# A change to a kernel

A Trainium2 kernel in Tile for eight cores. Each change is traced through the code before it is run; then its result is given, and at the end why.

## The inputs

From the reference program:

~~~python
D_MODEL = 1024
BATCH = 1
SEQ = 256
DEPTH = 2
GRID_W = 64
CTX_LEN = 256
FNET_GROUPS = 4
FNET_CH = 64
D_FNET = FNET_GROUPS * FNET_CH
MLA_HEADS = 6
MLA_Q_RANK = 256
MLA_KV_RANK = 128
MLA_NOPE = 64
MLA_ROPE = 32
MLA_QK = MLA_NOPE + MLA_ROPE
MLA_V = 64
SWA_HEADS = 6
SWA_KV_HEADS = 2
SWA_HEAD_DIM = 64
WINDOW = 128
BLOCK = 128
Q_BLOCK = 128
D_MIX = D_FNET + MLA_HEADS * MLA_V + SWA_HEADS * SWA_HEAD_DIM
IN_SIZES = (D_FNET, MLA_Q_RANK, MLA_KV_RANK, MLA_ROPE,
            SWA_HEADS * SWA_HEAD_DIM, SWA_KV_HEADS * SWA_HEAD_DIM, SWA_KV_HEADS * SWA_HEAD_DIM)
D_IN = sum(IN_SIZES)
IN_SPLITS = tuple(int(v) for v in np.cumsum(IN_SIZES)[:-1])
N_EXPERTS = 16
N_EXPERT_GROUPS = 4
EXPERTS_PER_GROUP = N_EXPERTS // N_EXPERT_GROUPS
TOP_K = 2
D_EXPERT = 512
ROPE_THETA = 10000.0
EPS = 1e-6
kernel_name = "hybrid_dit_fnet_mla_swa_moe"
~~~

The reference program's inputs, by name, type and shape, before any split over the cores:

~~~text
x: bfloat16 [1, 256, 1024]
c: bfloat16 [1, 1024]
ctx: bfloat16 [1, 256, 1024]
c_ctx: bfloat16 [1024]
ada_w: bfloat16 [2, 1024, 6144]
ada_b: bfloat16 [2, 6144]
norm1_g: bfloat16 [2, 1024]
norm2_g: bfloat16 [2, 1024]
w_in: bfloat16 [2, 1024, 1312]
fnet_w: bfloat16 [2, 4, 64, 64]
mla_cq_g: bfloat16 [2, 256]
mla_ckv_g: bfloat16 [2, 128]
mla_w_uq: bfloat16 [2, 256, 576]
mla_w_uk: bfloat16 [2, 128, 384]
mla_w_uv: bfloat16 [2, 128, 384]
mla_q_g: bfloat16 [2, 96]
mla_k_g: bfloat16 [2, 96]
swa_q_g: bfloat16 [2, 64]
swa_k_g: bfloat16 [2, 64]
swa_sink: bfloat16 [2, 6]
w_out: bfloat16 [2, 1024, 1024]
router_w: bfloat16 [1024, 16]
router_b: bfloat16 [16]
exp_w_gate: bfloat16 [2, 16, 1024, 512]
exp_w_up: bfloat16 [2, 16, 1024, 512]
exp_w_down: bfloat16 [2, 16, 512, 1024]
~~~

## The kernel

This version passes the check below. Parts that the changes do not touch are left out, as marked.

~~~python
import numpy as np
import ml_dtypes
import concourse.bass as bass
from concourse import mybir
F32 = mybir.dt.float32
BF = mybir.dt.bfloat16
FH = mybir.dt.float16
AF = mybir.ActivationFunctionType
OP = mybir.AluOpType
AX = mybir.AxisListType
G8 = [list(range(8))]
EPS = 1e-6
# ... lines 13 to 25 left out
CB_ID, CB_ONE, CB_US, CB_M16, CB_IOTA, CB_EB, CB_EC, CB_M32, CB_QK, CB_Q, CB_END = (
    0, 128, 256, 384, 400, 528, 656, 784, 848, 976, 1104)
CF_INVN, CF_INVE, CF_EPS, CF_END = 0, 1, 2, 3
def _consts():
    cb = np.zeros((128, CB_END), np.float64)
    pb = np.zeros((8, 128, 768), np.float64)
    cb[:, CB_ID:CB_ID + 128] = np.eye(128)
    cb[:, CB_ONE:CB_ONE + 128] = 1.0
    cb[:, CB_US:CB_US + 128] = np.triu(np.ones((128, 128)), 1)
# ... lines 35 to 41 stand in the diff
            if j >= 2:
                cb[q, CB_EB + 32 * j + q] = 3e25
            cb[q, CB_EC + 32 * j + q] = 3e25
    i = np.arange(64)
    cc = np.cos(2 * np.pi * np.outer(i, i) / 64) / 8.0
    ss = -np.sin(2 * np.pi * np.outer(i, i) / 64) / 8.0
    for g in range(2):
        pb[:, 64 * g:64 * g + 64, 512 + 64 * g:576 + 64 * g] = cc
        pb[:, 64 * g:64 * g + 64, 640 + 64 * g:704 + 64 * g] = ss
    cb[0, CB_QK:CB_QK + 64] = 0.125
    cb[1, CB_QK + 64:CB_QK + 128] = 1.0
    cb[0, CB_Q:CB_Q + 128] = 0.125
    pf = np.zeros((8, 128, 192), np.float32)
    part = np.arange(128)
    R, p = part // 16, part % 16
    for core in range(8):
        n = 32 * core + np.arange(32)
        for b in range(4):
            m = 32 * R + 16 * (b % 2) + p
# ... lines 61 to 63 left out
        for b in range(2):
            kpos = 32 * R + 16 * b + p
            dist = np.abs(kpos[None, :] - n[:, None])
            pb[core, :32, 256 + 128 * b:256 + 128 * (b + 1)] = np.where(dist <= 128, 0.0, -32768.0)
        def table(d):
# ... lines 69 to 73 left out
            co, si = np.cos(ang), np.sin(ang)
# ... lines 75 to 78 left out
            return co, si * sg
        for d, o in ((32, 0), (64, 64)):
            co, si = table(d)
            for half in range(2):
                r = 64 * half
                pf[core, r:r + 32, o:o + d] = co
                pf[core, r:r + 32, o + d:o + 2 * d] = si
                pf[core, r + 32:r + 64, o:o + d] = 1.0
        pf[core, 0:64, 0:64] *= 8 * 96 ** -0.5
    bf = ml_dtypes.bfloat16
    hd = {1: [None, None, 0, 3], 2: [1, 4, 2, 5]}
    sh = np.zeros((7, 256), np.float64)
    for t in (1, 2):
        for j in range(4):
            h = hd[t][j]
            sh[6 if h is None else h, 128 * (t - 1) + 32 * j:128 * (t - 1) + 32 * j + 32] = 1.0
    return (cb.astype(bf), pb.reshape(1024, 768).astype(np.float16), pf.reshape(1024, 192), sh.astype(bf))
def kernel(tc, ins, outs):
    nc = tc.nc
    V, A, T, P, S = nc.vector, nc.scalar, nc.tensor, nc.gpsimd, nc.sync
# ... lines 99 to 104 left out
    with ExitStack() as es:
        cp = es.enter_context(tc.sbuf_pool(name="const", bufs=1))
        wp = es.enter_context(tc.sbuf_pool(name="wts", bufs=1))
        ap_ = es.enter_context(tc.sbuf_pool(name="act", bufs=1))
        ep = es.enter_context(tc.sbuf_pool(name="exw", bufs=6))
        tp = es.enter_context(tc.sbuf_pool(name="tmp", bufs=1))
        ps1 = es.enter_context(tc.psum_pool(name="ps1", bufs=6))
# ... lines 112 to 114 left out
        def b1(name, dt=F32):
            return ps1.tile([128, 512 if dt == F32 else 1024], dt, name=name, tag="b1")
        def b2(name):
            return ps2.tile([128, 1024], F32, name=name, tag="b2")
# ... lines 119 to 123 left out
        S.dma_start(out=cc_raw[:, 0:1], in_=ins["c"].rearrange("a (p o) -> (a p) o", o=1))
        S.dma_start(out=cc_raw[:, 1:2], in_=ins["c_ctx"].rearrange("(p o) -> p o", o=1))
# ... lines 126 to 128 left out
        cb = cp.tile([128, CB_END], BF, name="cb")
        cf = cp.tile([128, CF_END], F32, name="cf")
        vecs = cp.tile([128, 128], BF, name="vecs")
        vec2 = cp.tile([6, 128], BF, name="vec2")
        A.dma_start(out=xin[0:32, :], in_=ins["x"][0])
        A.dma_start(out=xin[32:64, :], in_=ins["ctx"][0])
        A.dma_start(out=cb[:, 0:256], in_=cb_d[:, 0:256])
# ... lines 136 to 145 left out
        kt = ap_.tile([128, 448], FH, name="kt")
# ... lines 147 to 149 left out
        def cbs(o, n=128, p=128):
            return cb[0:p, o:o + n]
        ident = cbs(CB_ID)
        idh = cp.tile([128, 128], FH, name="idh")
        ones = cbs(CB_ONE)
        win, wout, wuq, wuk, wuv, wg, wu, wd = {}, {}, {}, {}, {}, {}, {}, {}
        inflight = []
        gate = []
        zz = cp.tile([128, 256], FH, name="zz")
        V.memset(zz[:], 0.0)
        def warm(n):
            d = b1("warm_ps")
            for _ in range(n):
                T.matmul(d[:, 0:256], lhsT=zz[:, 0:128], rhs=zz[:], start=True, stop=True)
# ... lines 164 to 172 left out
        def load_win(l):
            win[l] = wp.tile([128, 8, 1312], BF, name="win%d" % l, tag="win")
            for i in range(8):
                wload(win[l][:, i], ins["w_in"][l, 128 * i:128 * i + 128])
        def load_mla(l):
            wuq[l] = wp.tile([128, 2, 576], BF, name="wuq%d" % l, tag="wuq")
            wload(wuq[l][:], ins["mla_w_uq"][l].rearrange("(c p) f -> p c f", p=128))
            wuk[l] = wp.tile([128, 384], BF, name="wuk%d" % l, tag="wuk")
# ... lines 181 to 183 left out
        def load_wout(l):
            wout[l] = wp.tile([128, 8, 1024], BF, name="wout%d" % l, tag="wout")
            src = ins["w_out"][l, 0:640].rearrange("(c p) f -> p c f", p=128)
            for i, n in ((0, 2), (2, 2), (4, 1)):
                wload(wout[l][:, i:i + n], src[:, i:i + n])
            for h in range(2):
                wload(wout[l][64 * h:64 * h + 64, 5:8], ins["w_out"][l, 640 + 192 * h:832 + 192 * h].rearrange("(i p) f -> p i f", p=64))
        EXP = [(0, "exp_w_gate", 8), (0, "exp_w_up", 8), (1, "exp_w_gate", 8), (1, "exp_w_up", 8), (0, "exp_w_down", 4), (1, "exp_w_down", 4)]
        def load_exp(l, which=range(6)):
            for k in which:
                e, nm, n = EXP[k]
                t = {"exp_w_gate": wg, "exp_w_up": wu, "exp_w_down": wd}[nm]
                t[l, e] = ep.tile([128, n, 4096 // n], BF, name="%s%d%d" % (nm, l, e), tag="ew")
                src = ins[nm][l, e].rearrange("(c p) f -> p c f", p=128)
                for i in range(4):
                    wload(t[l, e][:, i * n // 4:(i + 1) * n // 4], src[:, i * n // 4:(i + 1) * n // 4])
        def load_ada(part, l, a, b, tag):
            adaw[part] = wp.tile([128, b - a], BF, name="adaw%d" % part, tag=tag)
            for o in range(0, b - a, 1024):
                wload(adaw[part][:, o:o + 1024], ins["ada_w"][l, :, a + o:a + o + 1024])
        col = {}
        def phase(bufs, n):
            if "ctx" in col:
                col["ctx"].__exit__(None, None, None)
            col["ctx"] = tc.collective(replica_groups=G8, shared_outs=[b_[:] for b_ in bufs], sems=n)
            col["cc"] = col["ctx"].__enter__()
            col["i"] = 0
        def ag(dst, src, pat, mode="repeat"):
            cc = col["cc"]
            recv = cc.sems[col["i"]]
            col["i"] += 1
            inc = cc.remote_dma_broadcast_einops(dst, src, remote_sem=recv, sizes=({"p": 16} if "(R p)" in pat else None), **{mode: pat})
            cc.wait_inc(recv, inc, acquire=[dst])
        def attn_bufs(l):
            UA[l] = ap_.tile([128, 4, 256], FH, name="UA%d" % l, tag="UA")
            VA[l] = ap_.tile([128, 4, 512], FH, name="VA%d" % l, tag="big2")
# ... lines 220 to 223 left out
        UA, VA, KA, ade = {}, {}, {}, {}
# ... lines 225 to 228 left out
        P.dma_start(out=vecs[0:96, :], in_=ins["ada_b"].rearrange("l (r f) -> (l r) f", f=128))
        P.dma_start(out=vecs[96:112, :], in_=ins["norm1_g"].rearrange("l (r f) -> (l r) f", f=128))
        P.dma_start(out=vecs[112:128, :], in_=ins["norm2_g"].rearrange("l (r f) -> (l r) f", f=128))
        P.dma_start(out=vec2[0:4, :], in_=ins["mla_cq_g"].rearrange("l (r f) -> (l r) f", f=128))
        P.dma_start(out=vec2[4:6, :], in_=ins["mla_ckv_g"][:, :])
# ... lines 234 to 237 left out
        pf = cp.tile([128, 192], F32, name="pf")
# ... lines 239 to 256 left out
        V.tensor_tensor(csil[:], ctmp[:], cc_raw[:], op=OP.mult)
# ... lines 258 to 261 left out
        def ada_mm(part, n, lo=0, ps=None):
            if part == 0:
                warm(14)
            if ps is None:
                ps = b1("ada_ps")
            for i in range(lo, n):
                if part == 0 and i == 8:
                    warm(4)
# ... lines 270 to 272 left out
        def ada_send(part, ps, l, v0, nv):
            n = nv * 8
            mine = ap_.tile([128, 2 * n], F32, name="ada_m%d" % part, tag="ada_m")
            cpi = V.tensor_copy(mine[:], ps[:, 0:2 * n])
            if part == 0:
                dep(inflight[2], cpi.ins, "first exchange ahead of the weights")
            ev = ade[part]
            ag(ev[:], mine[:], "R p f -> S p R f")
            return lambda: ada_fin(part, ev, l, v0, nv)
        def ada_fin(part, ev, l, v0, nv):
            n = nv * 8
            dst = mod[:, l, v0:v0 + nv].rearrange("p v c s -> p (v c) s")
            bias = vT[:, 48 * l + 8 * v0:48 * l + 8 * (v0 + nv)].unsqueeze(2).to_broadcast([128, n, 2])
            E = V
            if part == 0:
                V.tensor_reduce(dst.rearrange("p a s -> p (a s)"), ev[:].rearrange("p r f -> p f r"), axis=AX.X, op=OP.add)
            else:
                E = P
                P.tensor_tensor(ev[:, 0:4], ev[:, 0:4], ev[:, 4:8], op=OP.add)
                P.tensor_tensor(ev[:, 0:2], ev[:, 0:2], ev[:, 2:4], op=OP.add)
                P.tensor_tensor(dst.rearrange("p a s -> p (a s)"), ev[:, 0], ev[:, 1], op=OP.add)
            E.tensor_tensor(dst, dst, bias, op=OP.add)
        modA = cp.tile([128, 2, 2, 8, 2], F32, name="modA")
        fin0 = ada(0, 0, 0, 2)
        xT = cp.tile([128, 8, 64], F32, name="xT")
        xps = b1("x_ps", BF)
        for c in range(8):
            T.transpose(xps[:, 64 * c:64 * c + 64], xin[:, 128 * c:128 * c + 128], cb[0:64, 0:64])
        V.tensor_copy(xT[:].rearrange("p c t -> p (c t)"), xps[:, 0:512])
        V.tensor_copy(idh[:], ident)
# ... lines 303 to 307 left out
        T.matmul(pt[:, 128:134], lhsT=vec2[:], rhs=cb[0:6, 0:6], start=True, stop=True)
        warm(5)
        V.tensor_copy(vT[:], pt[:, 0:128])
        V.tensor_copy(v2T[:], pt[:, 128:134])
        def mod_scale(l, which):
            g = vT[:, 96 + 16 * which + 8 * l:96 + 16 * which + 8 * l + 8].unsqueeze(2).to_broadcast([128, 8, 2])
            P.tensor_scalar(modA[:, l, which], mod[:, l, 3 * which + 1], 1.0, None, op0=OP.add)
            P.tensor_tensor(modA[:, l, which], modA[:, l, which], g, op=OP.mult)
        ropeM = cp.tile([128, 2, 2, 32], F32, name="ropeM")
        ropeS = cp.tile([128, 2, 2, 4, 64], F32, name="ropeS")
        gqk = cp.tile([96, 2], F32, name="gqk")
# ... lines 319 to 321 left out
        V.memset(gqk[:], 1.0)
        def gains(l):
            E = P if l else V
            ps = b1("g_ps")
            T.matmul(ps[:, 0:160], lhsT=cb[0:2, CB_QK:CB_QK + 128], rhs=gm[:, l, :], start=True, stop=True)
            T.matmul(ps[:, 160:224], lhsT=cb[0:2, CB_Q:CB_Q + 128], rhs=gm[:, l, 96:160], start=True, stop=True)
            T.matmul(ps[0:96, 224:226], lhsT=gm[:, l, 0:96], rhs=cb[0:2, 0:2], start=True, stop=True)
            gsb = tp.tile([128, 226], F32, name="gsb")
            V.tensor_copy(gsb[:, 0:224], ps[:, 0:224])
# ... lines 331 to 348 stand in the diff
                for k in range(2):
                    T.matmul(p2[:, 128 * (2 * t + k):128 * (2 * t + k) + 128], lhsT=pb[:, 512 + 128 * k:640 + 128 * k], rhs=bd[:, l, t], start=True, stop=True)
            A.activation(bdw[:, l].rearrange("p t k e -> p (t k e)"), p2[:], AF.Copy)
        def sinks():
            p3 = b1("sk_ps")
            for t in range(2):
                T.matmul(p3[:, 2 * t:2 * t + 2], lhsT=shs[:, 128 * t:128 * t + 128], rhs=sk[:], start=True, stop=True)
            V.tensor_copy(sinkc[:].rearrange("p t l -> p (t l)"), p3[:, 0:4])
            V.tensor_scalar(nsink[:], sinkc[:], -1.0, None, op0=OP.mult)
        qzi = {0: 0, 2: 1, 1: 2, 3: 3, 5: 4, 4: 5}
        TH = [[("m", 0), ("m", 1), ("m", 2), ("m", 3)], [("m", 4), ("m", 5), ("s", 0), ("s", 3)], [("s", 1), ("s", 4), ("s", 2), ("s", 5)]]
        def norm_first(dst):
            sq = tp.tile([128, 8, 64], BF, name="sq")
            A.activation(sq[:], xT[:], AF.Square, scale=1.0 / 32)
            xa = tp.tile([128, 8, 64], F32, name="xa", tag="w0")
            V.tensor_tensor(xa[:], xT[:], vT[:, 96:104].unsqueeze(2).to_broadcast([128, 8, 64]), op=OP.mult)
# ... lines 365 to 368 left out
            warm(14)
            A.activation(r[:], ss[:, 0:64], AF.Ln, bias=cf[:, CF_EPS:CF_EPS + 1])
            A.activation(r[:], r[:], AF.Exp, scale=-0.5)
            load_tables()
            V.tensor_tensor(xa[:], xa[:], r[:].unsqueeze(1).to_broadcast([128, 8, 64]), op=OP.mult)
            fin0()
            sc = tp.tile([128, 8, 2], F32, name="sc1")
            V.tensor_scalar(sc[:], mod[:, 0, 1], 1.0, None, op0=OP.add)
            v4 = lambda t: t.rearrange("p c (s t) -> p c s t", s=2)
            for h in range(2):
                bc = lambda m: m[:, 4 * h:4 * h + 4].unsqueeze(3).to_broadcast([128, 4, 2, 32])
                V.tensor_tensor(v4(xa[:, 4 * h:4 * h + 4]), v4(xa[:, 4 * h:4 * h + 4]), bc(sc), op=OP.mult)
                V.tensor_tensor(v4(dst[:, 4 * h:4 * h + 4]), v4(xa[:, 4 * h:4 * h + 4]), bc(mod[:, 0, 0]), op=OP.add)
        def norm_mod(l, which, n, dst, mid=None):
            ns = n // 32
            sq = tp.tile([128, 8, 64], BF, name="sq")
            A.activation(sq[:, :, 0:n], xT[:, :, 0:n], AF.Square, scale=1.0 / 32)
            xa = tp.tile([128, 8, 64], F32, name="xa", tag="w0")
            v4 = lambda t: t[:, :, 0:n].rearrange("p c (s t) -> p c s t", s=ns)
            bc = lambda m: m[:, :, 0:ns].unsqueeze(3).to_broadcast([128, 8, ns, 32])
            V.tensor_tensor(v4(xa), v4(xT), bc(modA[:, l, which]), op=OP.mult)
            ss = b1("ss_ps")
            for c in range(8):
                T.matmul(ss[:, 0:n], lhsT=ones, rhs=sq[:, c, 0:n], start=(c == 0), stop=(c == 7))
            if mid:
                mid()
            r = tp.tile([128, 64], F32, name="rst")
            rh = tp.tile([128, 64], F32, name="rsh")
            A.activation(r[:, 0:n], ss[:, 0:n], AF.Ln, bias=cf[:, CF_EPS:CF_EPS + 1])
# ... lines 398 to 413 stand in the diff
            nq = 32 if last else 64
            W = win[l]
            hT = ap_.tile([128, 8, 64], FH, name="hT", tag="hT")
            if last:
                norm_mod(l, 0, 64, hT, lambda: warm(8))
            else:
                norm_first(hT)
            ckp = b1("ck_ps")
            cqp = b1("cq_ps")
            sps = b1("s_ps")
            ups = b1("u_ps")
# ... lines 425 to 431 stand in the diff
                    A.dma_start(out=pb[:], in_=pb_d[bass.ds(pids[0] * 128, 128), :])
                    A.dma_start(out=cb[:, 256:CB_QK], in_=cb_d[:, 256:CB_QK])
                T.matmul(ckp[:, 0:64], lhsT=W[:, c, CKV0:CKV0 + 128], rhs=hl, start=st, stop=sp)
                for i in range(2):
                    T.matmul(cqp[:, 64 * i:64 * i + 64], lhsT=W[:, c, CQ0 + 128 * i:CQ0 + 128 * i + 128], rhs=hl, start=(st and i == 0), stop=sp, skip_group_check=True)
                qv = W[:, c, QS0:QS0 + 384].rearrange("p (j i d) -> p i j d", j=2, i=3)
                lo = sps[0:64, 0:256].rearrange("p (i j d) -> p i j d", i=2, j=2)
                up = sps[64:128, 0:256].rearrange("p (i j d) -> p i j d", i=2, j=2)
                T.matmul(lo, lhsT=hl, rhs=qv[:, 0:2], start=st, stop=sp)
                T.matmul(up[:, 0], lhsT=hl, rhs=qv[:, 2], start=st, stop=False, skip_group_check=True)
                T.matmul(sps[64:128, 128:256], lhsT=hl, rhs=W[:, c, KS0:KS0 + 128], start=False, stop=sp, skip_group_check=True)
                T.matmul(ups[0:64, 0:256], lhsT=hl, rhs=W[:, c, U0:U0 + 256], start=st, stop=sp)
                T.matmul(ups[64:128, 0:128], lhsT=hl, rhs=W[:, c, VS0:VS0 + 128], start=st, stop=False, skip_group_check=True)
                T.matmul(ups[64:128, 128:160], lhsT=hl, rhs=W[:, c, KR0:KR0 + 32], start=False, stop=sp, skip_group_check=True)
            ckT = tp.tile([128, 64], FH, name="ckT")
            cqT = tp.tile([128, 2, 64], FH, name="cqT")
            csk = tp.tile([128, 64], BF, name="csk")
            csq = tp.tile([128, 2, 64], BF, name="csq")
            A.activation(csq[:].rearrange("p a t -> p (a t)"), cqp[:, 0:128], AF.Square)
            V.tensor_scalar(ckT[:], ckp[:, 0:64], v2T[:, 4 + l:5 + l], None, op0=OP.mult)
            A.activation(csk[:], ckp[:, 0:64], AF.Square)
            for i in range(2):
                V.tensor_scalar(cqT[:, i], cqp[:, 64 * i:64 * i + 64], v2T[:, 2 * l + i:2 * l + i + 1], None, op0=OP.mult)
# ... lines 455 to 513 stand in the diff
                T.transpose(tpm[0][0:96, 128 * h:128 * h + 128], mb[:, h], idh[:])
            for t in range(2):
                T.transpose(tps[:, 128 * t:128 * t + 128], sb[:, 2 * t:2 * t + 2].rearrange("p j d -> p (j d)"), idh[:])
            for h in range(2):
                T.transpose(tpm[1][0:96, 128 * h:128 * h + 128], mb[:, 4 + h], idh[:])
            tv = [tpm[k][0:96, 0:512 - 256 * k].rearrange("p (h r) -> p h r", r=128) for k in range(2)]
# ... lines 520 to 541 stand in the diff
                k, o = (0, o) if o < 256 else (1, o - 256)
                return KA[l][k][0:pr, :, o:o + 64].rearrange("p r (b q) -> p b r q", q=16)[:, b0:b1_]
            def qry(kind, h, t0):
                return qT[:, h, t0:t0 + 32] if kind == "m" else qz[:, qzi[h], t0:t0 + 32]
            mixT = ap_.tile([128, 8, 64], FH, name="mixT", tag="mixT")
            if not last:
                hooks["attn"]()
            fps = b1("ff_ps")
            for s_ in range(1 if last else 2):
# ... lines 551 to 555 left out
            for s_ in range(1 if last else 2):
# ... lines 557 to 562 left out
            groups = (False,) if last else (False, True)
            jobs = [(t, cq) for t in range(3) for cq in groups]
            st = {}
            def scores(k):
                t, cq = jobs[k]
                if cq and t < 2:
                    if "sc" not in st:
                        st["sc"] = b2("scc_ps")
# ... lines 571 to 575 left out
                for j, (kind, h) in enumerate(TH[t]):
                    T.matmul(s[32 * j:32 * j + 32, 0:256 if cq else 512], lhsT=qry(kind, h, 32 if cq else 0), rhs=keys(kind, h, 2 if cq else 0, 4),
                             start=True, stop=(cq or t == 0), skip_group_check=True)
                if t > 0 and cq:
                    T.matmul(s[:, 256:257], lhsT=shs[:, 128 * (t - 1):128 * t], rhs=sk[:, l:l + 1], start=True, stop=True, skip_group_check=True)
                if t > 0 and not cq:
                    T.matmul(s[:, 0:256], lhsT=cbs(CB_EB if t == 1 else CB_EC), rhs=pb[:, 256:512], start=False, stop=True, skip_group_check=True)
                st["s", k] = s
            def smA(k):
# ... lines 585 to 590 left out
                V.tensor_reduce(col(0), s[:, 0:w], axis=AX.X, op=OP.max, negate=True)
# ... lines 592 to 596 left out
                A.activation(pe[:, 0:w], s[:, 0:w], AF.Exp, bias=m, accum_out=col(2))
                if w == n and t > 0:
                    A.activation(col(3), sinkc[:, t - 1, l:l + 1], AF.Exp, bias=m)
                st["p", k] = (pe, col, n, w)
            def smB(k):
                t, cq = jobs[k]
                pe, col, n, w = st["p", k]
                if w == n and t > 0:
                    V.tensor_tensor(col(2), col(2), col(3), op=OP.add)
                V.reciprocal(col(4), col(2))
                dg = tq.tile([128, 128], FH, name="dg")
                V.tensor_scalar(dg[:], idh[:], col(4), None, op0=OP.mult)
# ... lines 609 to 626 left out
            def smV(t):
                pv = b1("pv_ps")
                for pr in range(2):
                    vo = 128 * (2 * t + pr) if 2 * t + pr < 3 else 384
                    for gi, cq in enumerate(groups):
                        bl = range(2) if cq else range(4)
                        for b in bl:
                            T.matmul(pv[:, 128 * pr + 64 * gi:128 * pr + 64 * gi + 64], lhsT=VA[l][:, b + (2 if cq else 0), vo:vo + 128],
# ... lines 635 to 643 left out
            if last:
                warm(8)
# ... lines 646 to 666 left out
            else:
                warm(6)
# ... lines 669 to 693 left out
                smC(5)
                smM(1)
                smV(2)
                smO(1)
                smM(2)
                smO(2)
            nb = 2 if last else 4
            HA = ap_.tile([128, nb, 1024], FH, name="HA%d" % l, tag="HA")
# ... lines 702 to 710 stand in the diff
                phase([HA, GA, RV, ade[2]], 6)
                a2.append(ada_mm(2, 30))
            resid(ov, l, 2, nq)
            C = 64 if last else 128
            h2 = ap_.tile([128, 8, 64], FH, name="h2", tag="hT")
            norm_mod(l, 1, nq, h2, (lambda: warm(8)) if last else (lambda: ada_mm(2, 48, 30, a2[0])))
            lg = b1("lg_ps")
            for c in range(8):
                T.matmul(lg[0:nq, 0:16], lhsT=h2[:, c, 0:nq], rhs=rw[:, c, :], start=(c == 0), stop=(c == 7))
            hps_ = [b1("hp_ps", FH) for _ in range(2)]
            h2r = ap_.tile([64, 1024], FH, name="h2r", tag="h2r")
            rt = tp.tile([64, 16, 16], F32, name="rt")
            col = lambda i, n=16: rt[0:nq, i, 0:n]
            A.activation(col(0), lg[0:nq, 0:16], AF.Exp, scale=-1.0)
            for i in range(2):
                for c in range(4):
                    T.transpose(hps_[i][0:nq, 128 * c:128 * c + 128], h2[:, 4 * i + c, 0:nq], idh[:])
                A.activation(h2r[0:nq, 512 * i:512 * i + 512], hps_[i][0:nq, 0:512], AF.Copy)
            ag(HA[:, 0:2], h2r[0:32, :], "R (b p) f -> S (R p) b f")
            V.tensor_scalar(col(0), col(0), 1.0, None, op0=OP.add)
            V.reciprocal(col(1), col(0))
            V.tensor_tensor(col(2), col(1), rb[0:nq, :], op=OP.add)
# ... lines 733 to 741 left out
            V.tensor_tensor(g4(8), g4(5), g4(6), op=OP.add)
            sel = col(11).rearrange("p (g e) -> p g e", e=4)
            V.tensor_tensor(sel, col(2).rearrange("p (g e) -> p g e", e=4), g4(6).unsqueeze(2).to_broadcast([nq, 4, 4]), op=OP.is_ge)
            V.tensor_reduce(col(9, 1), g4(8), axis=AX.X, op=OP.max)
            V.tensor_tensor(col(12), col(1), col(11), op=OP.mult)
            V.scalar_tensor_tensor(sel, g4(8).unsqueeze(2).to_broadcast([nq, 4, 4]), col(9, 1), col(12).rearrange("p (g e) -> p g e", e=4), op0=OP.is_ge, op1=OP.mult)
            V.tensor_reduce(col(13, 1), col(11), axis=AX.X, op=OP.add)
            V.reciprocal(col(13, 1), col(13, 1))
            gt = ap_.tile([64, 16], F32, name="gt", tag="gt")
            V.tensor_scalar(gt[0:nq, :], col(11), col(13, 1), None, op0=OP.mult)
            ag(GA[:], gt[0:nq, :], "R (b p) (S e) -> S (R p) b e", mode="rearrange")
            if not last:
                ag(HA[:, 2:4], h2r[32:64, :], "R (b p) f -> S (R p) b f")
            if not last:
                f2 = hooks["moe"]()
                gains(1)
                fnet(1)
                f2()
                mod_scale(1, 0)
                mod_scale(1, 1)
                warm(12)
            else:
# ... lines 764 to 770 stand in the diff
            for s_ in range(1, nb):
                T.matmul(rk[:, 2 * s_:2 * nb], lhsT=ones, rhs=mk[:, 0:2 * (nb - s_)], start=False, stop=(s_ == nb - 1), skip_group_check=True)
            V.tensor_copy(gb[:], GA[:])
            rv = tp.tile([128, 8], F32, name="rv")
            V.scalar_tensor_tensor(rv[:, 0:2 * nb], rk[:, 0:2 * nb], 1.0, mk[:], op0=OP.add, op1=OP.mult)
            yt = ap_.tile([128, nb, 1024], FH, name="yt%d" % l, tag="big1")
            def pick(o, n):
                Pm = ap_.tile([128, nb, 2, n], BF, name="Pm", tag="Pm")
                for b in range(nb):
                    for e in range(2):
                        if o:
                            V.tensor_scalar(Pm[:, b, e], cbs(CB_IOTA, n), float(o), rv[:, 2 * b + e:2 * b + e + 1], op0=OP.add, op1=OP.is_equal)
                        else:
                            V.tensor_scalar(Pm[:, b, e], cbs(CB_IOTA, n), rv[:, 2 * b + e:2 * b + e + 1], None, op0=OP.is_equal)
                return Pm
            def gather(Pm, n, first=False):
                hs = ap_.tile([128, 8, 2 * n], FH, name="hs", tag="hs")
                npc = 512 // (2 * n)
                banks = [b1("hs_ps") for _ in range(8 // npc)]
                def part(c2, bs):
                    for b in bs:
                        for k in range(npc):
                            mm = T.matmul(banks[c2][:, 2 * n * k:2 * n * k + 2 * n], lhsT=HA[:, b, 128 * (npc * c2 + k):128 * (npc * c2 + k) + 128], rhs=Pm[:, b].rearrange("p e s -> p (e s)"),
                                     start=(b == 0 and k == 0), stop=(b == nb - 1), skip_group_check=True)
                    return mm
                if nb == 4:
                    for c2 in range(8 // npc):
                        part(c2, (0, 1))
                for c2 in range(8 // npc):
                    mm = part(c2, range(nb)[-2:])
                    if c2 == 0 and first and not last:
                        gate.append(mm.ins)
                        load_exp(0, (4, 5))
# ... lines 804 to 807 left out
                    if c2 % 2:
                        A.activation(dst, hps[:], AF.Copy)
# ... lines 810 to 812 left out
            def sigmoid(gp):
# ... lines 814 to 816 left out
                A.activation(sg[:], gcl[:], AF.Exp, scale=-1.0)
                A.activation(sg[:], sg[:], AF.Ln, bias=1.0)
                sgh = tp.tile([128, 512], FH, name="sgh")
                A.activation(sgh[:], sg[:], AF.Exp, scale=-1.0)
                return gcl, sgh
            def finish(gcl, sgh, up, e=0):
                V.tensor_tensor(gcl[:], gcl[:], up[:], op=OP.mult)
                aT = tp.tile([128, 512], FH, name="aT%d" % e)
                V.tensor_tensor(aT[:], sgh[:], gcl[:], op=OP.mult)
                return aT
            def wide(Pm, hs):
                n = 128
                ysb = ap_.tile([128, 2, 1024], FH, name="ysb", tag="ysb")
                PTm = ap_.tile([128, 2, nb, 128], BF, name="PTm", tag="PTm")
                gsl = tp.tile([128, 2], F32, name="gsl")
                gu = {}
                for e in range(2):
# ... lines 834 to 841 left out
                    if e == 0:
                        gs = b1("gs_ps")
                        pps = b1("pps_ps", BF)
# ... lines 845 to 853 left out
                for e in range(2):
                    for hf in range(2):
# ... lines 856 to 859 left out
                        if last:
                            hw = slice(512 * hf, 512 * hf + 512)
                            V.scalar_tensor_tensor(ysb[:, e, hw], yp[:], gsl[:, e:e + 1], g2b[:, hw], op0=OP.mult, op1=OP.mult)
                        elif hf == 0:
                            V.tensor_scalar(ysb[:, e, 0:512], yp[:], gsl[:, e:e + 1], None, op0=OP.mult)
                        else:
                            A.activation(ysb[:, e, 512:1024], yp[:], AF.Copy, scale=gsl[:, e:e + 1])
                return PTm, ysb
            def narrow(Pm, hs):
                n = 64
                ysb = ap_.tile([128, 2, 1024], FH, name="ysb", tag="ysb")
                PTm = ap_.tile([128, 1, nb, 128], BF, name="PTm", tag="PTm")
# ... lines 872 to 874 left out
                for dst, w in ((gp, wg), (up, wu)):
                    for c in range(8):
                        for e in range(2):
                            T.matmul(dst[64 * e:64 * e + 64, :], lhsT=hs[:, c, n * e:n * e + n], rhs=w[l, e][:, c, :], start=(c == 0), stop=(c == 7), skip_group_check=True)
                gcl, sgh = sigmoid(gp)
                gs = b1("gs_ps")
                pps = b1("pps_ps", BF)
                for b in range(nb):
                    T.matmul(gs[:, 0:2], lhsT=Pm[:, b].rearrange("p e s -> p (e s)"), rhs=gb[:, b], start=(b == 0), stop=(b == nb - 1))
                for b in range(nb):
# ... lines 885 to 887 left out
                V.tensor_copy(PTm[:, 0].rearrange("p b t -> p (b t)"), pps[:, 0:128 * nb])
                ar = finish(gcl, sgh, up)
                atp = b1("at_ps", FH)
                for f in range(4):
                    T.transpose(atp[:, 128 * f:128 * f + 128], ar[:, 128 * f:128 * f + 128], idh[:])
                aT = tp.tile([128, 512], FH, name="aT1")
                V.tensor_copy(aT[:], atp[:, 0:512])
                for hf in range(2):
                    yp = b1("y_ps")
                    for f in range(4):
                        for e in range(2):
                            T.matmul(yp[64 * e:64 * e + 64, :], lhsT=aT[:, 128 * f + 64 * e:128 * f + 64 * e + 64], rhs=wd[l, e][:, f, 512 * hf:512 * hf + 512],
                                     start=(f == 0), stop=(f == 3), skip_group_check=True)
                    hw = slice(512 * hf, 512 * hf + 512)
                    V.scalar_tensor_tensor(ysb[:, 0, hw], yp[:], gsl[:, 0:1], g2b[:, hw], op0=OP.mult, op1=OP.mult)
                return PTm, ysb
            def scatter(PTm, ysb, ne, add):
                for b in range(nb):
                    for hf in range(2):
                        zp = b1("z_ps")
                        for e in range(ne):
                            T.matmul(zp[:], lhsT=PTm[:, e, b], rhs=ysb[:, e, 512 * hf:512 * hf + 512], start=(e == 0), stop=(e == ne - 1))
                        dst = yt[:, b, 512 * hf:512 * hf + 512]
                        if add:
                            V.tensor_tensor(dst, dst, zp[:], op=OP.add)
                        elif hf == 0:
                            V.tensor_copy(dst, zp[:])
                        else:
                            A.activation(dst, zp[:], AF.Copy)
# ... lines 917 to 919 left out
            for s_ in range(nb):
                T.matmul(cn[0:1, 0:2], lhsT=cb[:, CB_ONE:CB_ONE + 1], rhs=mk[:, 2 * s_:2 * s_ + 2], start=(s_ == 0), stop=(s_ == nb - 1))
            cnt = tp.tile([1, 1], mybir.dt.int32, name="cnt")
            V.tensor_reduce(cnt[:], cn[0:1, 0:2], axis=AX.X, op=OP.max)
            PTm, ysb = (narrow if last else wide)(Pm, hs)
            ET = mybir.EngineType
            load = nc.values_load(cnt[0:1, 0:1], engines=[ET.DVE, ET.PE, ET.Activation], min_val=0, max_val=128 * nb)
            scatter(PTm, ysb, 1 if last else 2, False)
            with tc.If(load > C, preferred_fallthrough_block=False):
                for o in range(C, 128 * nb, 128):
                    if o == C:
                        Pm = pick(o, 128)
                        scatter(*wide(Pm, gather(Pm, 128)), 2, True)
                    else:
                        with tc.If(load > o):
                            Pm = pick(o, 128)
                            scatter(*wide(Pm, gather(Pm, 128)), 2, True)
# ... lines 937 to 948 stand in the diff
            for b in range(nb):
                for c in range(8):
                    mm = T.matmul(cv[:, c, 16 * b:16 * b + 16], lhsT=RV[:, b, 128 * c:128 * c + 128], rhs=cbs(CB_M16, 16), start=True, stop=True)
            gate.append(mm.ins)
            load_wout(1)
            load_exp(1, range(4))
            warm(8)
            resid(cv, l, 5, nq)
        def g2_rows():
# ... lines 958 to 974 stand in the diff
            t = tp.tile([128, 8, 64], F32, name="rsd", tag="w0")
            V.tensor_tensor(t[:, :, 0:n].rearrange("p c (s t) -> p c s t", s=ns), psv[:, :, 0:n].rearrange("p c (s t) -> p c s t", s=ns),
                            mod[:, l, v, :, 0:ns].unsqueeze(3).to_broadcast([128, 8, ns, 32]), op=OP.mult)
            V.tensor_tensor(xT[:, :, 0:n], xT[:, :, 0:n], t[:, :, 0:n], op=OP.add)
        def at_attn():
            fin = ada(1, 0, 2, 4)
            fnet(0)
            P.dma_start(out=rw[:], in_=ins["router_w"].rearrange("(c p) e -> p c e", p=128))
            P.dma_start(out=rb[:], in_=ins["router_b"].rearrange("(o e) -> o e", o=1).broadcast_to([64, 16]))
            fin()
            mod_scale(0, 1)
        def at_moe():
            return ada_send(2, a2[0], 1, 0, 6)
        hooks = {"attn": at_attn, "moe": at_moe}
        OAs, a2, outp = [], [], []
        load_mla(0)
        load_ada(1, 0, 2048, 6144, "adaB")
        layer(0, False)
# ... lines 993 to 1004 stand in the diff
~~~

## The check

Each version is built for the chip and then run in the instruction-level simulator with its race detector on. The run must end, and the outputs must be finite and agree with the reference within bounds. A version can fail by a data race, a semaphore race, a deadlock, NaN or inf, wrong values, a read of memory that it has not written, or a refusal by the build. The simulator fills memory that was never written with NaN and refuses most reads of bytes that still belong to an earlier tile. Tile gives a tile its slot at its first write; tiles of one tag take their slots in the order in which the code first writes them, while other ready work may be reordered; a deadlock over slots is found when the kernel is built.

## Change 1, to the kernel above

~~~diff
--- before.py
+++ after.py
@@ -35,7 +35,8 @@
     for p in range(128):
         cb[p, CB_M16 + p % 16] = 1.0
         for b in range(2):
-            cb[p, CB_M32 + 48 * b + p % 16] = 1.0
+            t = 16 * b + p % 16
+            cb[p, CB_M32 + 32 * b + 16 * (t % 2) + t // 2] = 1.0
     cb[:, CB_IOTA:CB_IOTA + 128] = np.arange(1, 129)[None]
     for j in range(4):
         for q in range(32):
@@ -331,18 +332,16 @@
             V.tensor_copy(gsb[0:64, 224:226], ps[0:64, 224:226])
             V.tensor_tensor(gqk[0:64, l:l + 1], gsb[0:64, 224:225], gsb[0:64, 225:226], op=OP.mult)
             V.tensor_scalar(gqk[0:64, l:l + 1], gqk[0:64, l:l + 1], 96 ** -0.5, None, op0=OP.mult)
-            def tab(dst_c, dst_s, g, co, si, d):
-                q = d // 4
-                E.tensor_tensor(dst_c, g, co, op=OP.mult)
-                gv = g.rearrange("p (a h n) -> p a h n", a=2, h=2)
-                sv = si.rearrange("p (a h n) -> p a h n", a=2, h=2)
-                dv = dst_s.rearrange("p (a h n) -> p a h n", a=2, h=2)
+            def tab(dst_c, dst_s, g, co, si, j, d):
+                bc = lambda t: t.unsqueeze(1).to_broadcast([128, j, d])
+                E.tensor_tensor(dst_c, bc(g), bc(co), op=OP.mult)
                 for h in range(2):
-                    E.tensor_tensor(dv[:, :, h], gv[:, :, 1 - h], sv[:, :, h], op=OP.mult)
-            tab(ropeM[:, l, 0], ropeM[:, l, 1], gsb[:, 64:96], pf[:, 0:32], pf[:, 32:64], 32)
-            for j in range(4):
-                g = gsb[:, 160:224] if j < 2 else gsb[:, 96:160]
-                tab(ropeS[:, l, 0, j], ropeS[:, l, 1, j], g, pf[:, 64:128], pf[:, 128:192], 64)
+                    v = lambda t, k: t.rearrange("p (a h n) -> p a h n", a=2, h=2)[:, :, k].unsqueeze(1).to_broadcast([128, j, 2, d // 4])
+                    E.tensor_tensor(dst_s.rearrange("p j (a h n) -> p j a h n", a=2, h=2)[:, :, :, h], v(g, 1 - h), v(si, h), op=OP.mult)
+            tab(ropeM[:, l, 0:1], ropeM[:, l, 1:2], gsb[:, 64:96], pf[:, 0:32], pf[:, 32:64], 1, 32)
+            for j in range(2):
+                g = gsb[:, 96:160] if j else gsb[:, 160:224]
+                tab(ropeS[:, l, 0, 2 * j:2 * j + 2], ropeS[:, l, 1, 2 * j:2 * j + 2], g, pf[:, 64:128], pf[:, 128:192], 2, 64)
         def fnet(l):
             p2 = b1("f_ps")
             for t in range(2):
@@ -398,16 +397,15 @@
             A.activation(rh[:, 0:n], r[:, 0:n], AF.Exp, scale=-0.5)
             V.tensor_tensor(xa[:, :, 0:n], xa[:, :, 0:n], rh[:, 0:n].unsqueeze(1).to_broadcast([128, 8, n]), op=OP.mult)
             V.tensor_tensor(v4(dst), v4(xa), bc(mod[:, l, 3 * which]), op=OP.add)
-        def rope(E, x, tabc, tabs, j, d, nm):
+        def rope(E, x, tabc, tabs, j, d, nm, mid=None):
             t1 = tp.tile([128, j, d], F32, name=nm + "1")
             t2 = tp.tile([128, j, d], F32, name=nm + "2")
-            q = d // 4
-            vw = (lambda t: t) if len(x.shape) == 3 else (lambda t: t.rearrange("p (k h) d -> p k h d", k=2))
-            E.tensor_tensor(vw(t1[:]), x, vw(tabc), op=OP.mult)
+            v = lambda t, k: t.rearrange("p j (a h n) -> p j a h n", a=2, h=2)[:, :, :, k]
+            E.tensor_tensor(t1[:], x, tabc, op=OP.mult)
+            if mid:
+                mid()
             for h in range(2):
-                for a in range(2):
-                    o, i = (2 * a + h) * q, (2 * a + 1 - h) * q
-                    E.tensor_tensor(vw(t2[:])[..., o:o + q], x[..., i:i + q], vw(tabs)[..., o:o + q], op=OP.mult)
+                E.tensor_tensor(v(t2[:], h), v(x, 1 - h), v(tabs, h), op=OP.mult)
             E.tensor_tensor(t1[:], t1[:], t2[:], op=OP.add)
             return t1
         def layer(l, last):
@@ -425,7 +423,7 @@
             for c in range(8):
                 st, sp = (c == 0), (c == 7)
                 hl = hT[:, c, :]
-                if c == 1 and not last:
+                if c == 3 and not last:
                     gains(0)
                 if c == 4 and not last:
                     sinks()
@@ -455,59 +453,57 @@
             stp = b1("st_ps")
             mps = b2("m_ps")
             vps = b1("v_ps")
-            mv = mps[:].rearrange("p (k f) -> p k f", k=2)[:, :, 0:288].rearrange("p k (h d) -> p k h d", d=96)
+            mv = mps[:].rearrange("p (h d) -> p h d", d=128)[:, 0:6, 0:96]
             one = cb[:, CB_ONE:CB_ONE + 1]
             T.matmul(stp[64:128, 0:1], lhsT=csk[:], rhs=one, start=True, stop=True)
             T.matmul(stp[0:64, 0:1], lhsT=csq[:, 0], rhs=one, start=True, stop=False)
             T.matmul(stp[0:64, 0:1], lhsT=csq[:, 1], rhs=one, start=False, stop=True)
             for k in range(2):
-                T.matmul(mps[0:64, 512 * k:512 * k + 288], lhsT=cqT[:, 0], rhs=wuq[l][:, 0, 288 * k:288 * k + 288], start=True, stop=False)
-                T.matmul(mv[64:128, k, :, 0:64], lhsT=ckT[:], rhs=wuk[l][:, 192 * k:192 * k + 192].rearrange("p (h d) -> p h d", d=64), start=True, stop=True)
-                T.matmul(mps[0:64, 512 * k:512 * k + 288], lhsT=cqT[:, 1], rhs=wuq[l][:, 1, 288 * k:288 * k + 288], start=False, stop=True)
+                hd = slice(4 * k, 4 * k + 4 - 2 * k)
+                wq = lambda i: wuq[l][:, i].rearrange("p (h d) -> p h d", d=96)[:, hd]
+                T.matmul(mv[0:64, hd], lhsT=cqT[:, 0], rhs=wq(0), start=True, stop=False)
+                T.matmul(mv[64:128, hd, 0:64], lhsT=ckT[:], rhs=wuk[l][:].rearrange("p (h d) -> p h d", d=64)[:, hd], start=True, stop=True)
+                T.matmul(mv[0:64, hd], lhsT=cqT[:, 1], rhs=wq(1), start=False, stop=True)
             T.matmul(vps[64:128, 0:384], lhsT=ckT[:], rhs=wuv[l][:], start=True, stop=True)
             warm(14)
-            sv = tp.tile([128, 4, 64], F32, name="sv")
-            A.activation(sv[:].rearrange("p j d -> p (j d)"), sps[:, 0:256], AF.Copy)
+            sqs = tp.tile([128, 256], F32, name="sqs")
+            A.activation(sqs[:], sps[:, 0:256], AF.Square, scale=0.125)
+            rs = tp.tile([128, 4], F32, name="rs")
+            V.tensor_reduce(rs[:], sqs[:].rearrange("p (j d) -> p j d", d=64), axis=AX.X, op=OP.add)
             st4 = tp.tile([128, 4], F32, name="st4")
             A.activation(st4[:, 0:1], stp[:, 0:1], AF.Ln, scale=cf[:, CF_INVN:CF_INVN + 1], bias=cf[:, CF_EPS:CF_EPS + 1])
             A.activation(st4[:, 1:2], st4[:, 0:1], AF.Exp, scale=0.5)
+            sv = tp.tile([128, 4, 64], F32, name="sv")
+            A.activation(sv[:].rearrange("p j d -> p (j d)"), sps[:, 0:256], AF.Copy)
+            sr = rope(P, sv[:], ropeS[:, l, 0], ropeS[:, l, 1], 4, 64, "rs")
             ut = ap_.tile([64, 256], FH, name="ut", tag="ut")
             A.activation(ut[:], ups[0:64, 0:256], AF.Copy)
             ag(UA[l][:], ut[:], "R (b p) f -> S (R p) b f")
-            sr = rope(P, sv[:], ropeS[:, l, 0], ropeS[:, l, 1], 4, 64, "rs")
             if not last:
                 for h in range(2):
                     P.dma_start(out=bd[64 * h:64 * h + 64, :, :, 64 * h:64 * h + 64].rearrange("c l t e -> c (l t) e"),
                                 in_=ins["fnet_w"].rearrange("l (t h) c e -> h c (l t) e", h=2)[h])
-            sqs = tp.tile([128, 256], F32, name="sqs")
-            A.activation(sqs[:], sps[:, 0:256], AF.Square, scale=0.125)
-            V.tensor_scalar(mv[64:128, :, :, 64:96], ups[64:128, 128:160].unsqueeze(1).unsqueeze(1).to_broadcast([64, 2, 3, 32]),
-                            st4[64:128, 1:2], None, op0=OP.mult)
+            V.tensor_scalar(st4[:, 3:4], stp[:, 0:1], cf[:, CF_INVE:CF_INVE + 1], EPS * EPS, op0=OP.mult, op1=OP.add)
+            V.tensor_scalar(mv[64:128, :, 64:96], ups[64:128, 128:160].unsqueeze(1).to_broadcast([64, 6, 32]), st4[64:128, 1:2], None, op0=OP.mult)
             sqm = tp.tile([128, 6, 96], F32, name="sqm", tag="w0")
             for k in range(2):
-                A.activation(sqm[:, 3 * k:3 * k + 3], mv[:, k], AF.Square, scale=96 ** -0.5)
-            A.activation(st4[:, 2:3], st4[:, 0:1], AF.Exp, scale=-0.5)
-            V.tensor_scalar(st4[:, 3:4], stp[:, 0:1], cf[:, CF_INVE:CF_INVE + 1], EPS * EPS, op0=OP.mult, op1=OP.add)
-            vt = ap_.tile([128, 512], FH, name="vt", tag="vt")
-            A.activation(vt[64:128, 384:512], ups[64:128, 0:128], AF.Copy)
-            A.activation(vt[64:128, 0:384], vps[64:128, 0:384], AF.Copy, scale=st4[64:128, 2:3])
-            ag(VA[l][:], vt[64:128, :], "R (b p) f -> S (R p) b f")
-            rs = tp.tile([128, 4], F32, name="rs")
-            V.tensor_reduce(rs[:], sqs[:].rearrange("p (j d) -> p j d", d=64), axis=AX.X, op=OP.add)
+                A.activation(sqm[:, 4 * k:4 * k + 4 - 2 * k], mv[:, 4 * k:4 * k + 4 - 2 * k], AF.Square, scale=96 ** -0.5)
+                if k == 0:
+                    A.activation(rs[:], rs[:], AF.Ln, bias=cf[:, CF_EPS:CF_EPS + 1])
+                    A.activation(rs[:], rs[:], AF.Exp, scale=-0.5)
             rr = tp.tile([128, 6], F32, name="rr")
-            for k in range(2):
-                V.tensor_reduce(rr[:, 3 * k:3 * k + 3], sqm[:, 3 * k:3 * k + 3], axis=AX.X, op=OP.add)
-            A.activation(rs[:], rs[:], AF.Ln, bias=cf[:, CF_EPS:CF_EPS + 1])
-            A.activation(rs[:], rs[:], AF.Exp, scale=-0.5)
+            def squares():
+                for k in range(2):
+                    V.tensor_reduce(rr[:, 4 * k:4 * k + 4 - 2 * k], sqm[:, 4 * k:4 * k + 4 - 2 * k], axis=AX.X, op=OP.add)
+            mr = rope(V, mv[:, :, 64:96], ropeM[:, l, 0].unsqueeze(1).to_broadcast([128, 6, 32]), ropeM[:, l, 1].unsqueeze(1).to_broadcast([128, 6, 32]), 6, 32, "rm", squares)
             A.activation(rr[:], rr[:], AF.Ln, bias=st4[:, 3:4])
             A.activation(rr[:], rr[:], AF.Exp, scale=-0.5)
-            mr = rope(V, mv[:, :, :, 64:96], ropeM[:, l, 0].unsqueeze(1).to_broadcast([128, 6, 32]), ropeM[:, l, 1].unsqueeze(1).to_broadcast([128, 6, 32]), 6, 32, "rm")
+            mb = tp.tile([128, 6, 96], FH, name="mb")
+            for h in range(6):
+                A.activation(mb[:, h, 0:64], mv[:, h, 0:64], AF.Copy, scale=rr[:, h:h + 1])
+            V.tensor_tensor(mb[:, :, 64:96], mr[:], rr[:].unsqueeze(2).to_broadcast([128, 6, 32]), op=OP.mult)
             sb = tp.tile([128, 4, 64], FH, name="sb")
             V.tensor_tensor(sb[:], sr[:], rs[:].unsqueeze(2).to_broadcast([128, 4, 64]), op=OP.mult)
-            mb = tp.tile([128, 6, 96], FH, name="mb")
-            V.tensor_tensor(mb[:].rearrange("p (k h) d -> p k h d", k=2)[:, :, :, 0:64], mv[:, :, :, 0:64],
-                            rr[:].rearrange("p (k h) -> p k h", k=2).unsqueeze(3).to_broadcast([128, 2, 3, 64]), op=OP.mult)
-            V.tensor_tensor(mb[:, :, 64:96], mr[:], rr[:].unsqueeze(2).to_broadcast([128, 6, 32]), op=OP.mult)
             tpm = [b1("tm_ps", FH) for _ in range(2)]
             tps = b1("t_ps", FH)
             for h in range(4):
@@ -520,22 +516,27 @@
             V.tensor_scalar(kt[0:96, 0:256].rearrange("p (h t) -> p h t", t=64), tv[0][:, :, 64:128], gqk[:, l:l + 1], None, op0=OP.mult)
             ag(KA[l][0][:], kt[:, 0:256], "R p f -> S p R f")
             A.activation(kt[:, 384:448], tps[:, 192:256], AF.Copy)
-            ki = V.tensor_scalar(kt[0:96, 256:384].rearrange("p (h t) -> p h t", t=64), tv[1][:, :, 64:128], gqk[:, l:l + 1], None, op0=OP.mult)
+            V.tensor_scalar(kt[0:96, 256:384].rearrange("p (h t) -> p h t", t=64), tv[1][:, :, 64:128], gqk[:, l:l + 1], None, op0=OP.mult)
             ag(KA[l][1][:], kt[:, 256:448], "R p f -> S p R f")
-            if not last:
-                gate.append(ki.ins)
-                load_wout(0)
-                load_ada(2, 1, 0, 2048, "adaA")
-                load_ada(3, 1, 2048, 6144, "adaB")
-                load_exp(0, range(4))
-            else:
-                gate.append(ki.ins)
-                load_exp(1, (4, 5))
             qT = ap_.tile([96, 6, 64], FH, name="qT", tag="qT")
             V.tensor_copy(qz[0:64, 0:3].rearrange("p j t -> p (j t)"), tps[0:64, 0:192])
             V.tensor_copy(qz[64:128, 3:6].rearrange("p j t -> p (j t)"), tps[64:128, 0:192])
             A.activation(qT[:, 0:4], tv[0][:, :, 0:64], AF.Copy)
             A.activation(qT[:, 4:6], tv[1][:, :, 0:64], AF.Copy)
+            vt = ap_.tile([128, 512], FH, name="vt", tag="vt")
+            A.activation(st4[:, 2:3], st4[:, 0:1], AF.Exp, scale=-0.5)
+            A.activation(vt[64:128, 0:384], vps[64:128, 0:384], AF.Copy, scale=st4[64:128, 2:3])
+            vi = A.activation(vt[64:128, 384:512], ups[64:128, 0:128], AF.Copy)
+            ag(VA[l][:], vt[64:128, :], "R (b p) f -> S (R p) b f")
+            if not last:
+                gate.append(vi.ins)
+                load_wout(0)
+                load_ada(2, 1, 0, 2048, "adaA")
+                load_ada(3, 1, 2048, 6144, "adaB")
+                load_exp(0, range(2))
+            else:
+                gate.append(vi.ins)
+                load_exp(1, (4, 5))
             def keys(kind, h, b0, b1_):
                 o = h * 64 if kind == "m" else 384
                 pr = 96 if kind == "m" else 128
@@ -702,9 +703,9 @@
             GA = ap_.tile([128, nb, 2], F32, name="GA%d" % l, tag="GA")
             RV = ap_.tile([128, nb, 1024], FH, name="RV%d" % l, tag="big2")
             if last:
-                OA = wp.tile([128, 2, 1024], BF, name="OA", tag="win")
-                OAs.append(OA)
-                phase([HA, GA, RV, OA], 5)
+                OA = wp.tile([128, 2, 2, 512], BF, name="OA", tag="win")
+                OAs.extend(OA[:, h] for h in range(2))
+                phase([HA, GA, RV, *OAs], 5)
                 warm(8)
             else:
                 ada_buf(2, 48)
@@ -764,7 +765,10 @@
                 g2b = g2_rows()
                 warm(8)
             mk = tp.tile([128, nb * 2], BF, name="mk%d" % l, tag="mk")
-            V.tensor_scalar(mk[:], GA[:].rearrange("p b e -> p (b e)"), 0.0, None, op0=OP.is_gt)
+            mi = V.tensor_scalar(mk[:], GA[:].rearrange("p b e -> p (b e)"), 0.0, None, op0=OP.is_gt)
+            if not last:
+                gate.append(mi.ins)
+                load_exp(0, (2, 3))
             gb = tp.tile([128, nb, 2], FH, name="gb%d" % l, tag="gb")
             rk = b1("rk_ps")
             T.matmul(rk[:, 0:2 * nb], lhsT=cbs(CB_US), rhs=mk[:], start=True, stop=False, skip_group_check=True)
@@ -937,12 +941,12 @@
             ag(RV[:, 0:2], yt[:, 0:2], "R (S p) b f -> S (R p) b f", mode="rearrange")
             if not last:
                 ag(RV[:, 2:4], yt[:, 2:4], "R (S p) b f -> S (R p) b f", mode="rearrange")
+            warm(16)
             if last:
-                op_ = outp[0]
                 for hf in range(2):
                     hw = slice(512 * hf, 512 * hf + 512)
                     for b in range(nb):
-                        T.matmul(op_[0:32, hw], lhsT=cbs(CB_M32 + 32 * b, 32), rhs=RV[:, b, hw], start=False, stop=(b == nb - 1), skip_group_check=True)
+                        T.matmul(outp[hf][0:32, :], lhsT=cbs(CB_M32 + 32 * b, 32), rhs=RV[:, b, hw], start=False, stop=(b == nb - 1), skip_group_check=True)
                 return
             cps2 = b1("cmb_ps")
             cv = cps2[:].rearrange("p (c t) -> p c t", c=8)
@@ -958,17 +962,17 @@
             gh = tp.tile([128, 8], FH, name="gh")
             V.tensor_copy(gh[:], mod[:, 1, 5, :, 0])
             xh = tp.tile([128, 8, 32], FH, name="xh")
-            V.tensor_copy(xh[:], xT[:, :, 0:32])
+            V.tensor_copy(xh[:].rearrange("p c (b a) -> p c b a", b=2), xT[:, :, 0:32].rearrange("p c (a b) -> p c b a", b=2))
             g2b = tp.tile([128, 1024], F32, name="g2b")
             op_ = b2("out_ps")
-            outp.append(op_)
+            outp.extend(op_[:, 512 * h:512 * h + 512] for h in range(2))
             for hf in range(2):
                 gp = b1("g2_ps")
                 for c in range(4):
                     T.matmul(gp[:, 128 * c:128 * c + 128], lhsT=gh[:, 4 * hf + c:4 * hf + c + 1].to_broadcast([128, 128]), rhs=idh[:], start=True, stop=True)
                 A.activation(g2b[:, 512 * hf:512 * hf + 512], gp[:], AF.Copy)
             for c in range(8):
-                T.matmul(op_[0:32, 128 * c:128 * c + 128], lhsT=xh[:, c], rhs=idh[:], start=(c % 4 == 0), stop=False, skip_group_check=True)
+                T.matmul(outp[c // 4][0:32, 128 * (c % 4):128 * (c % 4) + 128], lhsT=xh[:, c], rhs=idh[:], start=(c % 4 == 0), stop=False, skip_group_check=True)
             return g2b
         def resid(psv, l, v, n):
             ns = n // 32
@@ -993,12 +997,13 @@
         attn_bufs(1)
         phase([UA[1], VA[1], *KA[1]], 4)
         layer(1, True)
-        op_ = outp[0]
-        xo = ap_.tile([32, 1024], BF, name="xo")
-        V.tensor_copy(xo[:, 0:512], op_[0:32, 0:512])
-        A.activation(xo[:, 512:1024], op_[0:32, 512:1024], AF.Copy)
-        OA = OAs[0]
-        ag(OA[:], xo[:], "R (b p) f -> S (R p) b f")
+        xo = ap_.tile([32, 2, 512], BF, name="xo")
+        for h in range(2):
+            if h == 0:
+                V.tensor_copy(xo[:, 0], outp[0][0:32, :])
+            else:
+                A.activation(xo[:, 1], outp[1][0:32, :], AF.Copy)
+            ag(OAs[h][:], xo[:, h], "R (b p) f -> S (R p) b f")
         col["ctx"].__exit__(None, None, None)
-        for b in range(2):
-            S.dma_start(out=outs[0][0].rearrange("(r b p) f -> b r p f", r=8, b=2)[b], in_=OA[:, b, :])
+        for h in range(2):
+            (S if h == 0 else A).dma_start(out=outs[0][0].rearrange("(q b) f -> q b f", b=2)[:, :, 512 * h:512 * h + 512], in_=OAs[h][:])
~~~

### Trace

1. Hunks in order.
   - Constant block CB_M32 (784..848): new column formula.
   - `gains`: `tab` now takes a head count and writes `ropeM`/`ropeS` through broadcast views.
   - `rope`: one op per `h`, plus a `mid` callback.
   - `gains(0)` moves from c == 1 to c == 3.
   - The middle of `layer`: `mps` goes from 512-column halves of 3 heads to 128 columns per head. `sqs`, `rs`, `sv`, `vt` and `st4[:, 2:3]` are reordered, `mb` is made by ACT per head, the VA send comes after both KA sends, and the weight loads are gated on `vi`.
   - `OA` becomes [128, 2, 2, 512], with two shared outputs.
   - After `mk`: gate `mi` and loads (2, 3).
   - `warm(16)` after the RV sends.
   - `outp` becomes two slices, `xh` is permuted, and the tail makes two sends and two stores.

2. CB_M32. With t = 16b + p%16, the column is 784 + 32b + 16*(t%2) + t//2.
   - b=0, p=0: t=0, row 0. b=0, p=15: t=15, row 16+7=23. b=1, p=15: t=31, row 16+15=31. The last column used is 784+32+31=847, inside the range that ends at `CB_QK` = 848.
   - So PSUM row 16*b' + a holds token 2a+b'. Does the residual follow? `xh` is viewed as (b a) and filled from `"p c (a b) -> p c b a"`, so xh column 16b+a holds token 2a+b. The two agree.
   - RV's block b holds, at (S p), row 16b+p of the sender's contribution, since its pattern is unchanged. That is the t in the formula.

3. Output order. `ag(OAs[h][:], xo[:, h], "R (b p) f -> S (R p) b f")` with p=16 puts row 16b+p of core R at partition 16R+p, slot b.
   - That is token 32R+2p+b = 2*(16R+p)+b. The store views DRAM as `"(q b) f -> q b f"` with b=2, so q=16R+p and row 2q+b is the same token.
   - Shapes are [128, 2, 512] on both sides. Each h goes to columns 512h..512h+512, so the two stores are disjoint.

4. Semaphore count in the last phase: HA, GA, RV[0:2], OA h=0, OA h=1, which are indices 0 to 4 with `phase(..., 5)`. The extra layer-0 sends do not run when `last`. Each send has its own `recv`, so no wait can be met by another increment. Layer 0's attention phase uses UA, KA0, KA1, VA in that order on every core, still four.

5. `outp`. `op_[:, 512 * h:512 * h + 512]` gives one bank each.
   - The residual loop: c=0 starts bank 0 and c=4 starts bank 1. c=1..3 and 5..7 find their columns' bits clear and overwrite, as the Trainium skill's PSUM page states for a matmul without `first_mm`.
   - RV matmuls then add with start=False, and `outp[hf][0:32, :]` covers columns all written. `warm(16)` uses another tile, hence another bank.
   - The readers at the end are V on bank 0 and A on bank 1.

6. `tab` shapes.
   - `ropeM[:, l, 0:1]` is [128,1,32], `bc(g)` is [128,1,32], and the swapped part is [128,1,2,8] on all operands.
   - `ropeS[:, l, 0, 2*j:2*j+2]` is [128,2,64], with parts [128,2,2,16].
   - j=0 uses `gsb[:, 160:224]` for heads 0,1 and j=1 uses 96:160, as the old `j < 2` test did. For h=0 the product is g part 1 times si part 0, as before.
   - Three free dims each fit the three 3-D patterns of the tensor_tensor layout. All operands are SBUF, so gpsimd is legal when l=1.
   - `ropeM`/`ropeS` are still written before `rope` in program order.

7. `rope`. For `sr`, x is `sv[:]`, [128,4,64], with parts [128,4,2,16]. For `mr`, x is `mv[:, :, 64:96]`, [128,6,32], with parts [128,6,2,8]. The broadcast table keeps a zero step on 6 and splits 32 into 2,2,8. Output part h takes input part 1-h, equal to the removed o/i arithmetic. Only x is in PSUM, so the one-PSUM-input rule holds.

8. `mps` banks. Slices: k=0 gives 0:4, k=1 gives 4:6.
   - Heads 0..3 cover columns 0..480, bank 0. Heads 4,5 cover 512..736, bank 1. No output crosses a bank.
   - The q group writes partitions 0-63 and the k group 64-127, which are different quadrants, so the k group's start does not clear q's bits before `wq(1)` accumulates.
   - rhs [128,4,96] matches out [64,4,96], and wuk gives [128,4,64].
   - Unwritten bytes? Columns 96..127 of each head are never in `mv`, which stops at 0:96. In rows 64:128, columns 64:96 come from the `V.tensor_scalar` before the Square reads them.

9. Statistics. `rs` is reduced from `sqs` before its Ln inside the k == 0 arm. `st4[:, 3:4]` is written before the `rr` Ln. `squares` reduces 0:4 and 4:6 after both Squares and before Ln(rr). `mb[:, h, 0:64]` takes a [128,1] fp32 scale and fills six heads, and 64:96 comes from `mr`. `st4[:, 2:3]` is written before the `vt` copy that reads it.

10. Slots of b1 (6). Does holding `ups` and `vps` past the transposes starve them?
    - After `warm(14)`, ck and cq are finished with; sps and stp end with the Square/Copy and the st4 ops, none of which depends on the transposes.
    - That leaves ups and vps, plus tm, tm, t: 5 of 6. The later tiles such as `ff_ps` come after the `vt` copies that free ups and vps.
    - Slots come from a free pool, so a tm tile need not take the slot of ups. No cycle follows.

11. Loads. The "ew" first writes still go 0,1 then 2,3 then 4,5, with six slots. (2,3) is issued after `mi` and ahead of `wide`, which reads `wg`/`wu` of e=1. `mi` needs GA, not those weights. The body of `wload` is left out; `gate.append` followed by a load is the form used elsewhere. `ki` has no reader left.

12. OA. Its size is 2*2*512*2 = 4096 bytes, as before, in tag "win". `b_[:]` on the slices is plain indexing. Two regions of one tile serve as shared outputs; they are disjoint, and each is acquired by its own wait before its store. How the builder keys them is not printed.

13. Weighing. No fault was found. The riskiest new access is the reordered token path through CB_M32, `xh` and the final store, closed by `"(q b) f -> q b f"` matching row 2*(16R+p)+b. Next are the longer PSUM lifetimes, closed by the count of 5 of 6. The forecast is a pass, with some doubt left for the split OA shared output and slot order.

Verdict before the run: it passes the check (chance of passing: 85 in 100).

### Result

The version passed the check.

## Why change 1 passed

A near version deadlocked:

~~~text
concourse.bass_interp.DeadlockException: Deadlock detected!
Tile hs_ps_3029 (needed by I-3022, BassTileConditionalBlock from kernel.py::932) is waiting for a slot of tag 'b1' of pool 'ps1' (bufs=6); only 2 of that tag's slots are held (by out_ps_2843, out_ps_2844), but this control-flow block can't start until as many are free as its body uses.
If the tiles on a line above must be live at the same time, raise bufs= for their tag or give some of them another tag.
Core 0, ins I-3498, InstRemoteDMABroadcastHostgenTriggerAnt from kernel.py::216 deadlocked waiting for instruction I-3259, InstTensorTensor from kernel.py::916 to complete in instruction I-3498
[cut]
~~~

From that version to this one:

~~~diff
--- before.py
+++ after.py
@@ -965,5 +965,6 @@
             V.tensor_copy(xh[:].rearrange("p c (b a) -> p c b a", b=2), xT[:, :, 0:32].rearrange("p c (a b) -> p c b a", b=2))
             g2b = tp.tile([128, 1024], F32, name="g2b")
-            outp.extend(b1("out_ps") for _ in range(2))
+            op_ = b2("out_ps")
+            outp.extend(op_[:, 512 * h:512 * h + 512] for h in range(2))
             for hf in range(2):
                 gp = b1("g2_ps")
~~~

The version could most easily have broken over PSUM slots, in the split of the output accumulator. `outp` is filled in `g2_rows`, before `pick`, and read only after the last `ag(RV...)`, so its tiles stay live across `with tc.If(load > C, ...)`. The line that keeps it right is `op_ = b2("out_ps")` with `outp.extend(op_[:, 512 * h:512 * h + 512] for h in range(2))`: the two halves are slices of one tile from the other PSUM pool and take none of the six `b1` slots.

The near version used `outp.extend(b1("out_ps") for _ in range(2))`. Its message shows those two tiles, `out_ps_2843` and `out_ps_2844`, holding two of tag `b1`'s six slots. The conditional block cannot start until as many slots are free as its body uses. Four were free, so its body needs more than four. The two are released only by the accumulation and copies after the If, and the send that the message names, made in `ag`, waits on `I-3259`, an add of a scatter.

The deciding rule, as the message puts it for tag `b1`, that this control-flow block can't start until as many of that tag's slots are free as its body uses, comes from the message. The passing kernel already held its accumulator in `b2("out_ps")`.

On a chip. No chip run of this version is shown, and a pass in the simulator leaves that open.

The trace in hindsight. Steps 5 and 8 close the bank risks soundly, but the deciding one, `b1` slots held across the If, was never examined: step 5 notes only "gives one bank each", and step 10 counts five of six for `ups`, `vps` and the transposes alone.

Step 13's "closed by the count of 5 of 6" holds for `ups` and `vps`, whose lifetimes the change lengthens. It does not cover `out_ps`, whose span the change leaves as it was and which `b2` keeps off that tag.

The doubt about two shared outputs in one `OA` tile, which rested on unprinted builder behaviour, is settled for the simulator by the pass. Steps 10 and 11 lean on left-out lines for the later `b1` tiles and `wload`. Step 4's "still four" is printed only for layer 1, in `phase([UA[1], VA[1], *KA[1]], 4)`: layer 0's phase call is left out, and `at_attn` also calls `ada(1, 0, 2, 4)` there. Step 2 places RV's rows at (S p), which is the sender's side of the pattern; in RV they stand at (R p), and the t of the formula is unaffected.

To carry over. When a change splits or moves a PSUM accumulator that stays live across a `tc.If`, count which tag's slots it holds there and whether the rest cover what the block's body uses.
